# A change to a kernel

A Trainium2 kernel in raw Bass for eight cores. Each change is traced through the code before it is run; then its result is given, and at the end why.

## The inputs

From the reference program:

~~~python
D_MODEL = 1024
BATCH = 8
SEQ = 2048
DEPTH = 1
DEC_BATCH = 32
DEC_SEQ = 32
PAST_LEN = 4096
CHUNK = 64
D_CONV = D_MODEL
D_POOL = D_MODEL
CONV_W = 3
POOL_WINDOWS = (2, 4, 8, 16)
N_POOL_GROUPS = len(POOL_WINDOWS)
POOL_GW = D_POOL // N_POOL_GROUPS
POOL_HIST = max(POOL_WINDOWS) - 1
PLE_DIM = 256
N_IN_COLS = 4 * D_CONV + 2 * D_POOL + 2 * D_MODEL
EPS = 1e-6
kernel_name = "gated_conv_pool_streaming_encoder_step"
def setup_inputs(seed: int = 0) -> dict:
    key = jax.random.key(seed)
    ks = jax.random.split(key, 20)
    f32 = jnp.float32
    nrm = lambda k, shape, scale: jax.random.normal(k, shape, f32) * scale
    return {
        "x_prompt": nrm(ks[0], (BATCH, SEQ, D_MODEL), 1.0),
        "x_sample": nrm(ks[1], (DEC_BATCH, DEC_SEQ, D_MODEL), 1.0),
        "p_prompt": nrm(ks[2], (DEPTH, BATCH, SEQ, PLE_DIM), 1.0),
        "p_sample": nrm(ks[3], (DEPTH, DEC_BATCH, DEC_SEQ, PLE_DIM), 1.0),
        "cache_conv": nrm(ks[4], (DEPTH, DEC_BATCH, CONV_W - 1, D_CONV), 1.0),
        "state_pool": nrm(ks[5], (DEPTH, DEC_BATCH, POOL_HIST, D_POOL), 1.0),
        "g_pre": 1.0 + nrm(ks[6], (DEPTH, D_MODEL), 0.05),
        "w_in": nrm(ks[7], (DEPTH, D_MODEL, N_IN_COLS), D_MODEL ** -0.5),
        "conv_w": nrm(ks[8], (DEPTH, CONV_W, D_CONV), CONV_W ** -0.5),
        "conv_b": nrm(ks[9], (DEPTH, D_CONV), 0.02),
        "w_grp": nrm(ks[10], (DEPTH, N_POOL_GROUPS, POOL_GW, POOL_GW), POOL_GW ** -0.5),
        "pool_scale": 1.0 + nrm(ks[11], (DEPTH, D_POOL), 0.05),
        "w_a_out": nrm(ks[12], (DEPTH, D_CONV, D_MODEL), D_CONV ** -0.5),
        "w_b_out": nrm(ks[13], (DEPTH, D_POOL, D_MODEL), D_POOL ** -0.5),
        "w_o": nrm(ks[14], (DEPTH, D_MODEL, D_MODEL), D_MODEL ** -0.5),
        "g_post": 1.0 + nrm(ks[15], (DEPTH, D_MODEL), 0.05),
        "w_ple": nrm(ks[16], (DEPTH, PLE_DIM, D_MODEL), PLE_DIM ** -0.5),
        "w_pgate": nrm(ks[17], (DEPTH, D_MODEL, D_MODEL), D_MODEL ** -0.5),
    }
~~~

## The kernel

This version passes the check below. Parts that the changes do not touch are left out, as marked.

~~~python
from contextlib import ExitStack
import numpy as np
import concourse.bass as bass
import concourse.mybir as mybir
from concourse.bass_utils import run_bass_kernel_spmd
F32 = mybir.dt.float32
BF16 = mybir.dt.bfloat16
AF = mybir.ActivationFunctionType
ALU = mybir.AluOpType
ENGS = ('pe', 'act', 'dve', 'pool', 'sp')
N_CORES = 8
D = 1024
EPS = 1e-6
WINS = (2, 4, 8, 16)
S_XA, S_BA, S_CA, S_ZA, S_XB, S_ZB, S_GA, S_GB = range(8)
SECS = (S_XA, S_CA, S_BA, S_ZA, S_ZB)
LAT = 0.12
DMA_RATE = ((0.0, 0.36), (4.4, 0.20), (7.0, 0.33), (46.0, 0.30))
DMA_LEAD = 1.3
SW_LEAD = 2.3
DMA_START = 2.6
DMA_TAIL = 0.7
MM = 0.2157
def dma_rate(t):
    return [r for t0, r in DMA_RATE if t0 <= t + 1e-9][-1]
def mm_us(n):
    return n / 2400.0 + 0.0025
def act_us(n, ptrs=0):
    return 0.19 + n / 1200.0 + 0.09 * ptrs
def dve_us(n):
    return 0.16 + n / 960.0
def chain_us(n):
    return 0.31 + n / 960.0
def pool_us(n):
    return 0.25 + n * 0.00205
class Region:
    __slots__ = ('name', 'lastw', 'since')
    def __init__(self, name):
        self.name = name
        self.lastw = []
        self.since = []
class Slot:
    __slots__ = ('ap', 'gate', 'owner', 'past', 'name')
    def __init__(self, ap, name, gate=()):
        self.ap = ap
        self.name = name
        self.gate = list(gate)
        self.owner = None
        self.past = []
class Buf:
    __slots__ = ('pools', 'slot', 'left', 'every', 'reg')
    def __init__(self, pools, name):
        self.pools = pools
        self.slot = None
        self.left = 0
        self.every = []
        self.reg = Region(name)
    @property
    def ap(self):
        return self.slot.ap
class Op:
    __slots__ = ('eng', 'emit', 'dur', 'key', 'deps', 'opens', 'bufs', 'dma', 'sem', 'users', 'missing',
                 'ready', 'done', 'at', 'clk', 'know', 'waits', 'tag', 'seq', 'hold', 'out')
class Plan:
    def __init__(self):
        self.all = []
        self.now = 0.0
        self.seqs = {}
        self.filler = None
        self.filler_until = 0.0
    def op(self, eng, emit, dur, key, ins=(), outs=(), opens=(), dma=None, sem=None, after=(), tag='', seq=None, hold=0.0, out=False):
        o = Op()
        o.eng, o.emit, o.dur, o.key, o.dma, o.sem, o.tag = eng, emit, dur, key, dma, sem, tag
        o.opens = list(opens)
        o.users, o.missing, o.ready, o.done, o.at = [], 0, 0.0, None, None
        o.clk, o.know, o.waits = None, None, None
        o.hold = hold
        o.out = out
        o.seq = None
# ... lines 80 to 123 left out
        def arrive(o):
            ready[o.eng].append(o)
            ready[o.eng].sort(key=lambda z: z.key)
# ... lines 127 to 197 left out
        def ring_next():
            heads = [r for r in rings.values() if r and r[0][0] <= dma_t + 1e-9]
            nxt = [r[0][0] for r in rings.values() if r and r[0][0] > dma_t + 1e-9]
            if heads:
                rate = dma_rate(dma_t) / len(heads)
                return min([dma_t + r[0][1] / rate for r in heads] + nxt + [t0 for t0, _ in DMA_RATE if t0 > dma_t + 1e-9])
            return min(nxt) if nxt else None
# ... lines 205 to 257 left out
        every.sort(key=lambda o: (o.at, pos[id(o)]))
# ... lines 259 to 287 left out
    def out_sems(self):
        last = {}
        for o in self.order['sp']:
            if o.out:
                last[o.sem] = o.at
        return sorted(last, key=last.get)
    def emit_all(self, nc, stack):
        sems = {c: stack.enter_context(nc.semaphore("s_" + c)) for c in self.cnt}
        block = stack.enter_context(nc.Block())
        names = {'pe': 'tensor', 'act': 'scalar', 'dve': 'vector', 'pool': 'gpsimd', 'sp': 'sync'}
        for eng in ENGS:
            def body(e, eng=eng):
                for o in self.order[eng]:
                    for c, v in o.waits:
                        e.wait_ge(sems[c], v)
                    sem = sems[o.clk[0]]
                    inc = 16 if o.dma is not None else 1
                    o.emit(e, lambda ins, sem=sem, inc=inc: ins.then_inc(sem, inc))
                if eng == 'sp':
                    for c in self.out_sems():
                        e.wait_ge(sems[c], self.cnt[c])
# ... lines 309 to 312 left out
def build_program():
    nc = bass.Bass("TRN2", target_bir_lowering=False)
    def din(name, shape):
        return nc.dram_tensor(name, shape, F32, kind="ExternalInput").ap()
    def dout(name, shape):
        return nc.dram_tensor(name, shape, F32, kind="ExternalOutput").ap()
# ... lines 319 to 322 left out
    g_pre = din("g_pre", [1, D])
# ... lines 324 to 334 left out
    wfold = nc.dram_tensor("wfold", [8 * 128, D], BF16, kind="Internal").ap()
    P = Plan()
    OP = P.op
    st = ExitStack()
    with st:
        def sb(name, shape, dt):
            return st.enter_context(nc.sbuf_tensor(name, shape, dt))
        def pool(name, n, shape, dt):
            return [Slot(sb(f"{name}{i}", shape, dt), f"{name}{i}") for i in range(n)]
        ident_b = sb("ident_b", [128, 128], BF16)
# ... lines 345 to 351 left out
        invcnt = sb("invcnt", [128, 4, 16], F32)
# ... lines 353 to 370 left out
        def f32slots(t, n, name, gate=()):
            v = t[:].bitcast(F32)
            return [Slot(v[:, i * 1024:(i + 1) * 1024], f"{name}{i}", gate) for i in range(n)]
        banks = [Slot(st.enter_context(nc.psum_tensor(f"ps{b}", [128, 512], F32)), f"ps{b}") for b in range(8)]
        p_w = [Slot(sb(f"w{i}", [128, 8, 128], BF16), f"w{i}") for i in range(6)]
        mview = mT_[:].rearrange("p (n k c) -> p n k c", n=9, k=8)
        p_wm = [Slot(mview[:, i, :, :], f"wm{i}") for i in range(9)]
        p_wh = []
        p_hq = [Slot(t[:, jj, 0:1024], f"hq{n}{jj}") for n, t in enumerate((vT, qT)) for jj in (6, 7)]
# ... lines 380 to 388 left out
        p_hb = pool("hb", 3, [128, D], BF16)
        p_x1T = pool("x1T", 2, [128, 8, 128], BF16)
        p_pT = pool("pT", 4, [128, 2, 128], BF16)
        R = {}
        def res(name):
            if name not in R:
                R[name] = Region(name)
            return R[name]
        def bank():
            return Buf([banks], "bank")
        idf = Buf([p_s], "idf")
        def f_idf(e, d):
            d(e.memset(idf.ap[:, 0:128], 1.0))
        OP('pool', f_idf, 0.2, -30.9, opens=[idf], tag='idf')
        def f_idf2(e, d):
            d(e.affine_select(out=idf.ap[:, 128:256], in_=idf.ap[:, 0:128], pattern=[[-1, 128]],
                              compare_op=ALU.is_equal, fill=0.0, base=0, channel_multiplier=1))
        OP('pool', f_idf2, 0.3, -30.8, ins=[idf], outs=[idf], tag='idf2')
        OP('dve', lambda e, d: d(e.tensor_copy(out=ident_b[:], in_=idf.ap[:, 128:256])), 0.3, -49.0, ins=[idf], outs=[res("ident")], tag='ident')
        OP('dve', lambda e, d: d(e.memset(ones[0:1, :], 1.0)), 0.1, -47.0, outs=[res("ones")], tag='ones')
        def f_c(e, d):
            e.memset(epsc[:], EPS)
            d(e.memset(mhalf[:], -0.5))
        OP('dve', f_c, 0.2, -49.5, outs=[res("consts")], tag='consts')
        OP('dve', lambda e, d: d(e.memset(stats[:], 0.0)), 0.3, -48.0, outs=[res("stats0")], tag='stats')
        OP('act', lambda e, d: d(e.activation(out=stats[:, 16, 7:8], in_=mhalf[:, 0:1], func=AF.Silu)), 1.6, -40.0,
           ins=[res("consts"), res("stats0")], outs=[res("warm_act")], tag='act0')
        grow = vT_[:].bitcast(F32)[:, 0:1024]
        r_vreg = res("vT_reg")
        wb = bank()
        def warm(n):
            def f(e, d):
                ins = None
                for _ in range(n):
                    ins = e.matmul(wb.ap[:, 0:128], lhsT=ident_b[:], rhs=ident_b[:], start=True, stop=True)
                d(ins)
            return f
        P.filler_dep = OP('pe', warm(4), 0.45, -35.0, ins=[res("ident")], opens=[wb], tag='warm')
        P.filler, P.filler_buf, P.filler_until = warm(4), wb, 12.5
        halves = []
        for half in range(2):
            info = Blk()
            info.half = half
            info.blocks = []
            for b in range(2 if half == 0 else 3):
                k = Blk()
                k.half, k.b = half, b
                k.samp = b == 2
                k.N = 128 if k.samp else 512
                k.rel = b * 512
                k.tok = 2048 if k.samp else half * 1024 + b * 512
                k.tiles = []
                for t in range(k.N // 128):
                    tl = Blk()
                    tl.blk = k
                    tl.rel = k.rel + t * 128
                    tl.row = k.tok + t * 128
                    tl.gi = tl.row // 128
                    k.tiles.append(tl)
                info.blocks.append(k)
            info.tiles = [t for k in info.blocks for t in k.tiles]
            halves.append(info)
        H1, H2 = halves
        def hreg(tl):
            return res(f"h_{tl.gi}")
        def areg(name, j, k):
            return res(f"{name}_{j}_{k.half}_{k.b}")
        T0 = 11.0
        PU = 6 * 8 * MM
        SU = 6 * 8 * mm_us(128)
        T_P1 = [T0, 0.0]
        T_P2 = [T0 + 16 * PU + 4 * 1.8, 0.0]
        T_P1[1] = T_P2[0] + 16 * 4 * 8 * MM
        P3U = 2 * 8 * MM * 2 + 4 * MM
        T_P2[1] = T_P1[1] + 8 * (2 * PU + SU) + 8 * P3U + 8 * 0.4
        T_P3 = T_P2[1] + 8 * 4 * 8 * (2 * MM + mm_us(128))
        norm_ops = []
        early_tr = []
        def norm(tl, key, key_load, pe_tr, load_after=(), hbs=None, hold=0.0, loaded=None, ev='dve'):
            gi = tl.gi
            half = tl.blk.half
            hb = Buf(hbs or [p_hb], f"hb{gi}")
            pk = -60.0 + gi if gi < 8 else key + 0.3
            if loaded is not None:
                x, o = loaded
            else:
                x = Buf([p_x], f"x{gi}")
                o = OP('sp', lambda e, d: d(e.dma_start(out=x.ap, in_=xd[tl.row:tl.row + 128, :])), 0.42, key_load, opens=[x], dma=0.524,
                       after=load_after, tag=f'ldx{gi}', seq='x' if gi < 8 else None)
            tl.load = o
            OP('act', lambda e, d: d(e.activation(out=hb.ap[:], in_=x.ap, func=AF.Square, accum_out=stats[:, gi, 0:1])), 1.25, key + 0.1, hold=hold,
               ins=[x, res("stats0")], outs=[res(f"st0_{gi}")], opens=[hb], tag=f'sq{gi}')
            OP('act', lambda e, d: d(e.activation(out=stats[:, gi, 1:2], in_=stats[:, gi, 0:1], func=AF.Identity, bias=epsc[:, 0:1], scale=1.0 / D)),
               0.39, key + 0.2, ins=[res(f"st0_{gi}"), res("consts")], outs=[res(f"st1_{gi}")], tag=f'ms{gi}')
            tl.pow = OP('pool', lambda e, d: d(e.tensor_tensor(out=stats[:, gi, 2:3], in0=stats[:, gi, 1:2], in1=mhalf[:, 0:1], op=ALU.pow)),
               0.57, pk, ins=[res(f"st1_{gi}"), res("consts")], outs=[res(f"st2_{gi}")], tag=f'pow{gi}')
            cols = ((0, 512), (512, 1024)) if gi == 0 else ((0, 1024),)
            for c0, c1 in cols:
                o = OP('dve', lambda e, d, c0=c0, c1=c1: d(e.scalar_tensor_tensor(
                    out=hb.ap[:, c0:c1], in0=x.ap[:, c0:c1], scalar=stats[:, gi, 2:3],
                    in1=gbc[:, c0:c1], op0=ALU.mult, op1=ALU.mult)),
                    dve_us(c1 - c0), key + 0.4 + 0.0001 * c0, ins=[x, res(f"st2_{gi}")] + [res(f"gbc{h}") for h in range(c0 // 512, c1 // 512)], outs=[hb], tag=f'hb{gi}')
                norm_ops.append(o)
            hv = hT[half]
            if pe_tr:
                tb = bank()
                def f_tr(e, d):
                    ins = None
                    bv = tb.ap[:].bitcast(BF16)
                    for k in range(8):
                        ins = e.transpose(out=bv[:, k * 128:(k + 1) * 128], in_=hb.ap[:, k * 128:(k + 1) * 128], identity=ident_b[:])
                    d(ins)
                o = OP('pe', f_tr, 0.6, key + 0.5, ins=[hb, res("ident")], opens=[tb], tag=f'tr{gi}')
                tl.done_r = hreg(tl)
                if ev == 'act':
                    OP('act', lambda e, d: d(e.copy(out=hv[:, :, tl.rel:tl.rel + 128], in_=tb.ap[:].bitcast(BF16).rearrange("p (k c) -> p k c", k=8))),
                       0.9, key + 0.6, ins=[tb], outs=[hreg(tl)], tag=f'ev{gi}')
                else:
                    OP('dve', lambda e, d: d(e.tensor_copy(out=hv[:, :, tl.rel:tl.rel + 128], in_=tb.ap[:].bitcast(BF16).rearrange("p (k c) -> p k c", k=8))),
                       0.7, key + 0.6, ins=[tb], outs=[hreg(tl)], tag=f'ev{gi}')
                if hbs is not None:
                    early_tr.append(o)
            else:
                o = OP('sp', lambda e, d: d(e.dma_start_transpose(out=hv[:, :, tl.rel:tl.rel + 128], in_=hb.ap[:])), 1.7, key + 0.5,
                       ins=[hb], outs=[hreg(tl)], dma=0.45, sem=f"htr{gi % 4}", tag=f'dtr{gi}')
                if hbs is not None:
                    early_tr.append(o)
        def blkw(t, b):
            return t[b * 128:(b + 1) * 128, :].rearrange("p (k c) -> p k c", k=8)
        def load_w(src, key, pools, name, after=(), rd=(), mb=0.524):
            w = Buf(pools, name)
            w_op = OP('pool', lambda e, d: d(e.dma_start(out=w.ap[:], in_=src)), 0.56, key, ins=list(rd), opens=[w], dma=mb, after=after, tag=name, seq='w')
            return w, w_op
        pe_hist = []
        def group(key, bk, N, parts, w, act, ins, opens, tag):
            def f(e, d):
                ins_ = None
                for kk in range(8):
                    ins_ = e.matmul(bk.ap[:, parts[0]:parts[1]], lhsT=w.ap[:, kk, :], rhs=act(kk), start=(kk == 0), stop=(kk == 7))
                d(ins_)
            o = OP('pe', f, 8 * mm_us(N), key, ins=ins, outs=([] if opens else [bk]), opens=([bk] if opens else []), tag=tag)
            pe_hist.append(o)
            return o
        def kview(ap, k):
            if k.samp:
                return ap[:, 0:128].rearrange("p (s c) -> p s c", s=4)
            return ap[:, 0:k.N]
        def tview(t, j, k):
            if k.samp:
                return t[:, j, k.rel:k.rel + 128].rearrange("p (s c) -> p s c", s=4)
            return t[:, j, k.rel:k.rel + k.N]
        def win(ap, k, off, lo, hi):
            if k.samp:
                return ap[:, 0:4 * (off + 32)].rearrange("p (s c) -> p s c", s=4)[:, :, lo:hi]
            return ap[:, lo:hi]
        def p1_groups(j, k, ws, key, tilewise, gs):
            N = k.N
            hv = hT[k.half]
            bks = [bank() for _ in gs]
            gops = []
            if tilewise:
                for n in tilewise:
                    end = min([c for c in tilewise if c > n] + [len(k.tiles)])
                    for i, g in enumerate(gs):
                        c0, c1 = n * 128, end * 128
                        go = group(key + 1.73 * max(i, n) + 0.1 * n + 0.01 * i, bks[i], c1 - c0, (c0, c1), ws[g],
                                   lambda kk, c0=c0, c1=c1: hv[:, kk, k.rel + c0:k.rel + c1], [ws[g]] + [hreg(t) for t in k.tiles[n:end]], n == 0, f'p1t_{j}_{k.rel // 128}_{g}_{n}')
                        gops.append(go)
            else:
                for i, g in enumerate(gs):
                    gops.append(group(key + 8 * mm_us(N) * i, bks[i], N, (0, N), ws[g], lambda kk: hv[:, kk, k.rel:k.rel + N],
                                      [ws[g]] + [hreg(t) for t in k.tiles], True, f'p1_{k.half}_{j}_{k.b}_{g}'))
            return bks, gops
        def p1_conv(j, k, ws, key, tilewise):
            N = k.N
            Es = 32 if k.samp else N
            (b_xa, b_ca, b_ba, b_za), gops = p1_groups(j, k, ws, key, tilewise, (0, 1, 2, 3))
            cw = lambda t: sml[:, j, t:t + 1]
            sm = res("sml")
            g8 = 8 * mm_us(N)
            ke = key + g8
            U = Buf([p_U], "U")
            tu = res(f"tu{j}")
            if k.samp:
                OP('dve', lambda e, d: d(e.tensor_copy(out=win(U.ap, k, 2, 0, 2), in_=hist[:, j, 0:8].rearrange("p (s c) -> p s c", s=4))),
                   0.16, ke, ins=[res("hist")], opens=[U], after=[gops[0]], tag='uin')
            else:
                OP('dve', lambda e, d: d(e.tensor_copy(out=U.ap[:, 0:2], in_=tails[:, j, 0:2])), 0.16, ke, ins=[tu], opens=[U], after=[gops[0]], tag='uin')
            xa = Buf([p_A], "xa")
            OP('act', lambda e, d: d(e.copy(out=kview(xa.ap, k), in_=kview(b_xa.ap, k))), act_us(N), ke + 0.01, ins=[b_xa], opens=[xa], tag='xa')
            OP('dve', lambda e, d: d(e.tensor_tensor(out=win(U.ap, k, 2, 2, 2 + Es), in0=kview(b_ca.ap, k), in1=kview(xa.ap, k), op=ALU.mult)),
               chain_us(N), ke + g8, ins=[b_ca, xa], outs=[U], tag='u')
            if k.samp:
                OP('dve', lambda e, d: d(e.tensor_copy(out=tails[:, j, 2:10].rearrange("p (s c) -> p s c", s=4), in_=win(U.ap, k, 2, 32, 34))),
                   0.2, ke + 6 * g8, ins=[U, res("tsu")], outs=[res(f"tsu{j}")], tag='uout')
            else:
                OP('dve', lambda e, d: d(e.tensor_copy(out=tails[:, j, 0:2], in_=U.ap[:, N:N + 2])), 0.16, ke + g8 + 0.01, ins=[U], outs=[tu], tag='uout')
            c = Buf([p_B], "c")
            cv = lambda: kview(c.ap, k)
            OP('act', lambda e, d: d(e.activation(out=cv(), in_=win(U.ap, k, 2, 2, 2 + Es), func=AF.Identity, bias=cw(3), scale=cw(2))),
               act_us(N, 2), ke + g8 + 0.02, ins=[U, sm], opens=[c], tag='c0')
            OP('dve', lambda e, d: d(e.scalar_tensor_tensor(out=cv(), in0=win(U.ap, k, 2, 1, 1 + Es), scalar=cw(1), in1=cv(), op0=ALU.mult, op1=ALU.add)),
               chain_us(N), ke + g8 + 0.03, ins=[U, sm, c], outs=[c], tag='c1')
            OP('dve', lambda e, d: d(e.scalar_tensor_tensor(out=cv(), in0=win(U.ap, k, 2, 0, Es), scalar=cw(0), in1=cv(), op0=ALU.mult, op1=ALU.add)),
               chain_us(N), ke + g8 + 0.04, ins=[U, sm, c], outs=[c], tag='c2')
            OP('dve', lambda e, d: d(e.tensor_tensor(out=cv(), in0=kview(b_ba.ap, k), in1=cv(), op=ALU.mult)),
               chain_us(N), ke + 2 * g8 + 0.05, ins=[b_ba, c], outs=[c], tag='c3')
            sz = Buf([p_sz], "sz")
            OP('act', lambda e, d: d(e.activation(out=kview(sz.ap, k), in_=kview(b_za.ap, k), func=AF.Silu)), act_us(N), ke + 3 * g8,
               ins=[b_za], opens=[sz], tag='sza')
            OP('dve', lambda e, d: d(e.tensor_tensor(out=tview(vT, j, k), in0=cv(), in1=kview(sz.ap, k), op=ALU.mult)),
               chain_us(N), ke + 3 * g8 + 0.1, ins=[c, sz, r_vreg], outs=[areg("v", j, k)], after=early_tr if j >= 6 and k.half == 0 else (), tag='v')
        def p1_pool(j, k, ws, key):
            N = k.N
            Es = 32 if k.samp else N
            jp = j // 2
            W = WINS[jp]
# ... lines 606 to 608 left out
            X = Buf([p_X], "X")
# ... lines 610 to 615 left out
            E = 16 + Es
# ... lines 617 to 626 left out
                def f(e, d, cur=cur, nxt=nxt, nlo=nlo, w=w):
                    d(e.tensor_tensor(out=win(nxt.ap, k, 16, nlo, E), in0=win(cur.ap, k, 16, nlo, E), in1=win(cur.ap, k, 16, nlo - w, E - w), op=ALU.add))
# ... lines 629 to 632 left out
            if first:
                fx = Buf([p_sg], "fx")
                OP('dve', lambda e, d: d(e.tensor_tensor(out=fx.ap[:, 0:16], in0=sw.ap[:, 16:32], in1=invcnt[:, jp, :], op=ALU.mult)), 0.2,
                   ke + 1.79, ins=[sw, res("invcnt")], opens=[fx], tag='fx')
            OP('dve', lambda e, d: d(e.scalar_tensor_tensor(out=win(sw.ap, k, 16, 16, E), in0=win(sw.ap, k, 16, 16, E), scalar=1.0 / W,
                                                             in1=win(X.ap, k, 16, 16, E), op0=ALU.mult, op1=ALU.subtract)),
# ... lines 639 to 642 left out
            OP('dve', lambda e, d: d(e.scalar_tensor_tensor(out=tview(qT, j, k), in0=win(sw.ap, k, 16, 16, E), scalar=sml[:, j, 4:5], in1=kview(zb.ap, k),
                                                             op0=ALU.mult, op1=ALU.mult)),
               dve_us(N), ke + 1.9, ins=[sw, zb, res("sml")], outs=[areg("q", j, k)], after=early_tr if j >= 6 and k.half == 0 else (), tag='q2')
        def fold(jp, wt, ws, key):
            for c in range(2):
                w = ws[c]
                for hh in range(2):
                    bk = bank()
                    def f(e, d, bk=bk, c=c, hh=hh):
                        ins = None
                        for i in range(4):
                            kk = 4 * hh + i
                            for cb in range(2):
                                ins = e.matmul(bk.ap[:, i * 128:(i + 1) * 128], lhsT=wt[cb].ap[:, kk, :], rhs=wgrp[:, jp, cb, c * 128:(c + 1) * 128],
                                               start=(cb == 0), stop=(cb == 1))
                        d(ins)
                    OP('pe', f, 8 * mm_us(128), key + 0.45 * (2 * c + hh), ins=list(wt) + [res(f"wgrp{jp}")], opens=[bk], tag=f'fold{jp}')
                    OP('act' if hh else 'dve', (lambda e, d, bk=bk, hh=hh, w=w: d(e.copy(out=w.ap[:, 4 * hh:4 * hh + 4, :], in_=bk.ap[:].rearrange("p (k c) -> p k c", k=4)))) if hh else
                       (lambda e, d, bk=bk, hh=hh, w=w: d(e.tensor_copy(out=w.ap[:, 4 * hh:4 * hh + 4, :], in_=bk.ap[:].rearrange("p (k c) -> p k c", k=4)))),
                       act_us(512) if hh else dve_us(512), key - 30.0 + 0.45 * (2 * c + hh), ins=[bk], outs=[w], tag='foldev')
                j = 2 * jp + c
                OP('sp', lambda e, d, w=w, j=j: d(e.dma_start(out=wfold[j * 128:(j + 1) * 128, :].rearrange("p (k c) -> p k c", k=8), in_=w.ap[:])), 0.42, key + 4.0,
                   ins=[w], outs=[res(f"wfold{j}")], dma=0.26, sem=f"stwf{j % 2}", tag=f'stwf{j}')
        def hist_fold(key):
            bk = bank()
            OP('dve', lambda e, d: d(e.tensor_copy(out=hist16[:], in_=hist[:, :, 8:68])), 0.7, key - 1.0, ins=[res("hist")], outs=[res("hist16")], tag='hist16')
            def f(e, d):
                ins = None
                for j in range(8):
                    jp, c = j // 2, j % 2
                    for cb in range(2):
                        ins = e.matmul(bk.ap[:, j * 60:(j + 1) * 60], lhsT=wgrp[:, jp, cb, c * 128:(c + 1) * 128], rhs=hist16[:, 2 * jp + cb, :],
                                       start=(cb == 0), stop=(cb == 1))
                d(ins)
            OP('pe', f, 1.0, key, ins=[res("hist16")] + [res(f"wgrp{g}") for g in range(4)], opens=[bk], tag='histf')
            OP('dve', lambda e, d: d(e.tensor_copy(out=hist[:, :, 8:68], in_=bk.ap[:, 0:480].rearrange("p (j c) -> p j c", j=8))), 0.7, key + 1.0,
               ins=[bk, res("hist16")], outs=[res("histf")], tag='histev')
        def raw_xb(j, w, key):
            bk = bank()
            def f(e, d):
                ins = None
                for kk in range(8):
                    ins = e.matmul(bk.ap[:, 0:75].rearrange("p (s c) -> p s c", s=5), lhsT=w.ap[:, kk, :],
                                   rhs=hT[1][:, kk, 992:1152].rearrange("p (s c) -> p s c", s=5)[:, :, 17:32], start=(kk == 0), stop=(kk == 7))
                d(ins)
            OP('pe', f, 0.42, key, ins=[w] + [hreg(t) for t in H2.tiles[7:]], opens=[bk], tag=f'raw{j}')
            OP('dve', lambda e, d: d(e.tensor_copy(out=tails[:, j, 10:85], in_=bk.ap[:, 0:75])), 0.25, key + 2.0, ins=[bk, res("tsx")], outs=[res(f"tsx{j}")], tag='rawev')
        p2_last = [None]
        def p2_unit(j, k, ws, key, gate_m):
            N = k.N
            others = [kb for kb in halves[k.half].blocks if kb is not k] if (k.half, j) != (1, 7) else []
            hv = hT[k.half]
            g8 = 8 * mm_us(N) + sum(8 * mm_us(kb.N) for kb in others)
            key = key + sum(8 * mm_us(kb.N) * (1 if others else 4) for kb in halves[k.half].blocks[:k.b])
            bks = [bank() for _ in range(4)]
            srcs = [(lambda kk: hv[:, kk, k.rel:k.rel + N], [hreg(t) for t in k.tiles])] * 2 + [
                (lambda kk: vT[:, kk, k.rel:k.rel + N], [areg("v", jj, k) for jj in range(8)]),
                (lambda kk: qT[:, kk, k.rel:k.rel + N], [areg("q", jj, k) for jj in range(8)])]
            for g, (act, rr) in enumerate(srcs):
                o = group(key + g8 * g, bks[g], N, (0, N), ws[g], act, [ws[g]] + rr, True, f'p2_{k.half}_{j}_{k.b}_{g}')
                (k.p2h if g < 2 else k.p2v).append(o)
            ke = key + 8 * mm_us(N)
            tt = []
            for g in range(2):
                t = Buf([p_A if g == 0 else p_B], "t")
                tt.append(t)
                OP('act', lambda e, d, t=t, g=g: d(e.activation(out=t.ap[:, 0:N], in_=bks[g].ap[:, 0:N], func=AF.Tanh, scale=0.5)), act_us(N), ke + g8 * g,
                   ins=[bks[g]], opens=[t], tag='tanh')
            for g in range(2):
                OP('dve', lambda e, d, g=g: d(e.scalar_tensor_tensor(out=tt[g].ap[:, 0:N], in0=tt[g].ap[:, 0:N], scalar=1.0, in1=bks[2 + g].ap[:, 0:N],
                                                                    op0=ALU.add, op1=ALU.mult)),
                   chain_us(N), ke + g8 * (2 + g), ins=[tt[g], bks[2 + g]], outs=[tt[g]], tag='gate')
            OP('pool', lambda e, d: d(e.tensor_tensor(out=mT[:, j, k.rel:k.rel + N], in0=tt[0].ap[:, 0:N], in1=tt[1].ap[:, 0:N], op=ALU.add)),
               pool_us(N), ke + g8 * 3 + 0.8, ins=tt, outs=[areg("m", j, k)], after=gate_m, tag='m')
        def p3_tile(tl, key, bigx, big, step, pe_tr, last):
            gi = tl.gi
            k = tl.blk
            pT = Buf([p_pT], "pT")
            OP('pool', lambda e, d: d(e.dma_start(out=pT.ap[:], in_=pd[gi * 128:(gi + 1) * 128, :].rearrange("p (k c) -> p k c", k=2))), 0.56, key - 8.0,
               opens=[pT], dma=0.13, tag=f'ldp{gi}')
            x = Buf(bigx, "xr")
            OP('sp', lambda e, d: d(e.dma_start(out=x.ap, in_=xd[tl.row:tl.row + 128, :])), 0.42, key - 8.0, opens=[x], dma=0.524, tag=f'ldxr{gi}')
            ob = [bank(), bank()]
            hb = Buf([p_hb], "x1b")
            ow = Buf(big, "ow")
            for h in range(2):
                def f(e, d, h=h):
                    ins = None
                    for kk in range(8):
                        ins = e.matmul(ob[h].ap[:], lhsT=mT[:, kk, tl.rel:tl.rel + 128], rhs=wo[:, kk, h * 512:(h + 1) * 512], start=(kk == 0), stop=(kk == 7))
                    d(ins)
# ... lines 734 to 755 left out
            if pe_tr:
                tb = bank()
                def f_tr(e, d):
                    ins = None
                    bv = tb.ap[:].bitcast(BF16)
                    for kk in range(8):
                        ins = e.transpose(out=bv[:, kk * 128:(kk + 1) * 128], in_=hb.ap[:, kk * 128:(kk + 1) * 128], identity=ident_b[:])
                    d(ins)
                OP('pe', f_tr, 0.6, key - 4.0, ins=[hb, res("ident")], opens=[tb], tag='x1tr')
                OP('dve', lambda e, d: d(e.tensor_copy(out=x1T.ap[:], in_=tb.ap[:].bitcast(BF16).rearrange("p (k c) -> p k c", k=8))), 0.7, key - 4.0,
                   ins=[tb], opens=[x1T], tag='x1ev')
            else:
                OP('sp', lambda e, d: d(e.dma_start_transpose(out=x1T.ap[:], in_=hb.ap[:])), 1.7, key + 5.0, ins=[hb], opens=[x1T], dma=0.45, tag=f'dtx{gi}')
            pieces = ((0, 256), (256, 512), (512, 768), (768, 896), (896, 1024)) if last else ((0, 512), (512, 1024))
            for h, (c0, c1) in enumerate(pieces):
                sl = slice(c0, c1)
                n = c1 - c0
                bg, be = bank(), bank()
                def f_g(e, d, bg=bg, sl=sl, n=n):
                    ins = None
                    for kk in range(8):
                        ins = e.matmul(bg.ap[:, 0:n], lhsT=x1T.ap[:, kk, :], rhs=wpg[:, kk, sl], start=(kk == 0), stop=(kk == 7))
                    d(ins)
                def f_e(e, d, be=be, sl=sl, n=n):
                    ins = None
                    for kk in range(2):
                        ins = e.matmul(be.ap[:, 0:n], lhsT=pT.ap[:, kk, :], rhs=wple[:, kk, sl], start=(kk == 0), stop=(kk == 1))
                    d(ins)
                og = []
                if not last:
                    og.append(OP('pe', f_g, 8 * mm_us(n), key + step + 0.2 + 0.2 * h, ins=[x1T] + [res(f"wpg{m}") for m in range(8)], opens=[bg], tag=f'g{gi}'))
                OP('pe', f_e, 2 * mm_us(n), key + step + 0.3 + 0.2 * h - (3.0 if last else 0.0), ins=[pT, res("wple")], opens=[be], after=og + (x1_ops if last else []), tag=f'e{gi}')
                if last:
                    OP('pe', f_g, 8 * mm_us(n), key + step + 0.2 + 0.2 * h, ins=[x1T] + [res(f"wpg{m}") for m in range(8)], opens=[bg], tag=f'g{gi}')
                sg = Buf([p_sg, p_A] if last else [p_sg], "sg")
                yr = Region("y") if last else owh[h]
                ke = key + step + 2.0 + (1.1 if last else 2.2) * h
                OP('act', lambda e, d, bg=bg, sg=sg, n=n: d(e.activation(out=sg.ap[:, 0:n], in_=bg.ap[:, 0:n], func=AF.Tanh, scale=0.5)), act_us(n), ke, ins=[bg], opens=[sg], tag='sig')
                OP('dve', lambda e, d, be=be, sg=sg, n=n: d(e.scalar_tensor_tensor(out=sg.ap[:, 0:n], in0=sg.ap[:, 0:n], scalar=1.0, in1=be.ap[:, 0:n], op0=ALU.add, op1=ALU.mult)),
                   dve_us(n), ke + 0.5, ins=[be, sg], outs=[sg], tag='eg')
                eng = 'dve' if last else 'pool'
                OP(eng, lambda e, d, sl=sl, sg=sg, n=n: d(e.tensor_tensor(out=ow.ap[:, sl], in0=sg.ap[:, 0:n], in1=ow.ap[:, sl], op=ALU.add)),
                   (dve_us(n) if eng == 'dve' else pool_us(n)), ke + 0.8, ins=[sg, ow, owh[c0 // 512]], outs=[yr], tag='y')
                if last:
                    OP('sp', lambda e, d, sl=sl: d(e.dma_start(out=yd[tl.row:tl.row + 128, sl], in_=ow.ap[:, sl])), 0.42, ke + 1.0,
                       ins=[ow, yr], dma=0.00052 * n, sem=f"st{h}_{gi}", out=True, tag=f'sty{gi}')
            if not last:
                OP('sp', lambda e, d: d(e.dma_start(out=yd[tl.row:tl.row + 128, :], in_=ow.ap)), 0.42, key + step + 5.0, ins=[ow, owh[0], owh[1]], dma=0.524,
                   sem=f"st_{gi % 4}", out=True, tag=f'sty{gi}')
        x0 = Buf([p_x], "x0")
        x0_load = OP('sp', lambda e, d: d(e.dma_start(out=x0.ap, in_=xd[0:128, :])), 0.42, -39.5, opens=[x0], dma=0.524, tag='ldx0', seq='x')
        OP('sp', lambda e, d: d(e.dma_start(out=grow[0:1, :], in_=g_pre[0:1, :])), 0.4, -39.0, outs=[r_vreg], dma=0.02, sem="ld_g", tag='ldg', seq='x')
        gb = [bank(), bank()]
        for h in range(2):
            OP('pe', lambda e, d, h=h: d(e.matmul(gb[h].ap[:], lhsT=ones[0:1, :], rhs=grow[0:1, h * 512:(h + 1) * 512], start=True, stop=True)),
               1.7, -30.0 + h, ins=[res("ones"), r_vreg], opens=[gb[h]], tag='gbc_mm')
            OP('dve', lambda e, d, h=h: d(e.tensor_copy(out=gbc[:, h * 512:(h + 1) * 512], in_=gb[h].ap[:])), dve_us(512), -29.0 + h,
               ins=[gb[h]], outs=[res(f"gbc{h}")], tag='gbc_cp')
        for n, tl in enumerate(H1.tiles[:5]):
            norm(tl, -20.0 + n, -38.0 + n + (1.0 if n else -1.5), True, loaded=(x0, x0_load) if n == 0 else None, ev='act', hbs=[p_hb, p_hq] if n > 2 else None)
        def f_t0(e, d):
            e.memset(ptail[:], 0.0)
            d(e.memset(tails[:], 0.0))
        OP('pool', f_t0, 0.85, -18.0, after=[H1.tiles[1].pow], outs=[res(f"tu{j}") for j in range(8)] + [res(f"tx{j}") for j in range(8)] + [res("tsu"), res("tsx")], tag='tails0')
        def f_inv(e, d):
            ins = None
            for g, W in enumerate(WINS):
                ins = e.memset(invcnt[:, g, W - 1:16], 1.0 / W)
                for t in range(W - 1):
                    ins = e.memset(invcnt[:, g, t:t + 1], 1.0 / (t + 1))
            d(ins)
        OP('pool', f_inv, 1.1, 8.0, after=[H1.tiles[2].pow], outs=[res("invcnt")], tag='invcnt')
        OP('sp', lambda e, d: d(e.dma_start(out=sml[:], in_=sm5.rearrange("p (j c) -> p j c", j=8))), 0.4, -33.0, outs=[res("sml")], dma=0.3, sem="ld_sml", tag='ldsml', seq='x')
        OP('dve', lambda e, d: d(e.tensor_copy(out=stats[:, 16, 1:2], in_=wb.ap[:, 0:1])), 0.2, -10.5, ins=[wb, H1.tiles[3].done_r], outs=[res("warm_out")], tag='warm_out')
        wins = {}
        w_ops = {}
        def load_secs(half, j, key, pools, secs, after=()):
            ws = wins.setdefault((half, 1, j), [None] * 6)
            for g in secs:
                ws[g], w_ops[(half, j, g)] = load_w(blkw(w_in, SECS[g] * 8 + j), key + 1.5 * g, pools, f'w{half}{j}{g}', after)
        def load_wt(jp, key, pools, after=()):
            wt = []
            wf = [Buf(pools, f'wf{jp}{c}') for c in range(2)]
            for cb in range(2):
                w, o = load_w(w_xbt[(2 * jp + cb) * 128:(2 * jp + cb + 1) * 128, :].rearrange("p (k c) -> p k c", k=8), key + 0.1 * cb, pools, f't{jp}{cb}', after)
                wt.append(w)
            o = OP('pool', lambda e, d: d(e.dma_start(out=wgrp[:, jp, :, :], in_=w_grp[jp * 256:(jp + 1) * 256, :].rearrange("(k p) c -> p k c", k=2))), 0.6,
                   key + 0.3, outs=[res(f"wgrp{jp}")], opens=wf, dma=0.26, sem=f"ld_wgrp{jp}", tag='ldwgrp', seq='w')
            return wt, wf
        def load_p2(half, j, key, pools):
            ws = []
            for g, src in enumerate((blkw(w_in, S_GA * 8 + j), blkw(w_in, S_GB * 8 + j), blkw(w_a_out, j), blkw(w_b_out, j))):
                w, o = load_w(src, key + 1.5 * g, pools, f'v{half}{j}{g}')
                ws.append(w)
            wins[(half, 2, j)] = ws
            return o
        FU = 4 * 8 * mm_us(128)
        G8 = 8 * MM
        def h2_norms(j, kj):
            for n in {2: (), 3: (0, 1), 4: (2, 3), 5: (4, 5), 6: (6, 7), 7: (8,)}[j]:
                norm(H2.tiles[n], kj + 5.0 + 8.0 * (n % 2), kj - 10.0 + 8.0 * (n % 2), False, load_after=[w_ops[(0, j, 4)]], hold=4.0)
        load_secs(0, 0, -32.0, [p_w, p_wm], (0, 1, 2, 3), [H1.tiles[1].load])
        load_secs(0, 1, -22.0, [p_w, p_wm], (0, 1, 2, 3))
        for n, tl in enumerate(H1.tiles[5:]):
            norm(tl, -10.0 + n, -32.0 + n, True, hbs=[p_hq, p_hb], load_after=[w_ops[(0, 1, 1)]], ev='act')
        wt, wf = load_wt(0, -14.0, [p_w, p_wm], [H1.tiles[5].load])
        load_secs(0, 0, -13.0, [p_w, p_wm], (4,))
        load_secs(0, 1, -12.0, [p_w, p_wm], (4,))
        kp = T_P1[0]
        b0 = H1.blocks[0]
        parts = []
        for lo, hi in ((4, 5), (5, 8)):
            k = Blk()
            k.half, k.b, k.samp, k.N, k.rel, k.tiles = 0, 1, False, (hi - lo) * 128, lo * 128, H1.tiles[lo:hi]
            parts.append(k)
        p1_conv(0, b0, wins[(0, 1, 0)], kp, (0, 1, 2, 3))
# ... lines 872 to 878 left out
        for j in range(2):
            wins[(0, 1, j)][5] = wf[j]
            for k in H1.blocks:
                p1_pool(j, k, wins[(0, 1, j)], kp + FU + (2 * j + k.b) * 2 * G8)
        for jp in range(1, 4):
            kp = T_P1[0] + jp * (4 * PU + FU)
            pools = [p_w, p_wm] if jp < 3 else [p_wm, p_w]
            wt, wf = load_wt(jp, (kp - 42.0) if jp > 1 else -8.0, pools)
            for j in (2 * jp, 2 * jp + 1):
                kj = kp + FU + (j % 2) * 2 * PU
                load_secs(0, j, (kj - 40.0) if j > 2 else -6.0, pools, (0, 1, 2, 3, 4))
            fold(jp, wt, wf, kp - 4.0)
            for j in (2 * jp, 2 * jp + 1):
# ... lines 892 to 908 left out
        for name, dst, src, nk in (("wo", wo, w_o, 8), ("wpg", wpg, w_pgate, 8)):
# ... lines 910 to 957 left out
        for n, tl in enumerate(H2.tiles):
# ... lines 959 to 962 left out
_NC_CACHE = {}
def kernel(x_prompt, x_sample, p_prompt, p_sample, cache_conv, state_pool, g_pre, w_in, conv_w, conv_b,
           w_grp, pool_scale, w_a_out, w_b_out, w_o, g_post, w_ple, w_pgate):
    f = lambda a: np.ascontiguousarray(np.asarray(a, dtype=np.float32))
# ... lines 967 to 997 left out
~~~

## The check

Each version is built for the chip and then run in the instruction-level simulator with its race detector on. The run must end, and the outputs must be finite and agree with the reference within bounds. A version can fail by a data race, a semaphore race, a deadlock, NaN or inf, wrong values, a read of memory that it has not written, or a refusal by the build. The simulator fills memory that was never written with NaN and refuses most reads of bytes that still belong to an earlier tile. The race detector takes semaphore waits and drains, with what follows from them, as order. Queue order serves between TensorE's matmuls and transposes, except in the row-tile case below; on another engine it does not order a compute instruction's write after an earlier compute instruction's read, whatever the distance. It also counts as data races, when nothing orders them, two engines on one PSUM bank and 32-partition quadrant, reads included; two matmuls from different row tiles of one tiling mode into one bank and quadrant; and two Pool instructions in which different Q7 cores both read or both write the same 16 partitions, the cores being counted from each operand's start partition. A wait on an engine's compute instruction covers its earlier compute instructions. Most reads of SBUF or PSUM bytes last written under another tensor's name are refused, padding included.

## Change 1, to the kernel above

~~~diff
--- before.py
+++ after.py
@@ -418,10 +418,8 @@
         wb = bank()
         def warm(n):
             def f(e, d):
-                ins = None
-                for _ in range(n):
-                    ins = e.matmul(wb.ap[:, 0:128], lhsT=ident_b[:], rhs=ident_b[:], start=True, stop=True)
-                d(ins)
+                d(e.matmul(wb.ap[:, 0:n * 128].rearrange("p (a c) -> p a c", a=n), lhsT=ident_b[:], rhs=ident_b[:].unsqueeze(1).broadcast_to([128, n, 128]),
+                           start=True, stop=True))
             return f
         P.filler_dep = OP('pe', warm(4), 0.45, -35.0, ins=[res("ident")], opens=[wb], tag='warm')
         P.filler, P.filler_buf, P.filler_until = warm(4), wb, 12.5
@@ -451,6 +449,8 @@
         H1, H2 = halves
         def hreg(tl):
             return res(f"h_{tl.gi}")
+        def hregs(tiles):
+            return [hreg(t) for t in tiles] + [res(f'hx{t.gi}') for t in tiles if t.gi < 8]
         def areg(name, j, k):
             return res(f"{name}_{j}_{k.half}_{k.b}")
         T0 = 11.0
@@ -464,7 +464,7 @@
         T_P3 = T_P2[1] + 8 * 4 * 8 * (2 * MM + mm_us(128))
         norm_ops = []
         early_tr = []
-        def norm(tl, key, key_load, pe_tr, load_after=(), hbs=None, hold=0.0, loaded=None, ev='dve'):
+        def norm(tl, key, key_load, pe_tr, load_after=(), hbs=None, hold=0.0, loaded=None):
             gi = tl.gi
             half = tl.blk.half
             hb = Buf(hbs or [p_hb], f"hb{gi}")
@@ -500,12 +500,13 @@
                     d(ins)
                 o = OP('pe', f_tr, 0.6, key + 0.5, ins=[hb, res("ident")], opens=[tb], tag=f'tr{gi}')
                 tl.done_r = hreg(tl)
-                if ev == 'act':
-                    OP('act', lambda e, d: d(e.copy(out=hv[:, :, tl.rel:tl.rel + 128], in_=tb.ap[:].bitcast(BF16).rearrange("p (k c) -> p k c", k=8))),
-                       0.9, key + 0.6, ins=[tb], outs=[hreg(tl)], tag=f'ev{gi}')
-                else:
-                    OP('dve', lambda e, d: d(e.tensor_copy(out=hv[:, :, tl.rel:tl.rel + 128], in_=tb.ap[:].bitcast(BF16).rearrange("p (k c) -> p k c", k=8))),
-                       0.7, key + 0.6, ins=[tb], outs=[hreg(tl)], tag=f'ev{gi}')
+                for h, eng in enumerate(('act', 'dve')):
+                    src = lambda h=h: tb.ap[:].bitcast(BF16).rearrange("p (k c) -> p k c", k=8)[:, 4 * h:4 * h + 4, :]
+                    dst = hv[:, 4 * h:4 * h + 4, tl.rel:tl.rel + 128]
+                    if eng == 'act':
+                        OP('act', lambda e, d, src=src, dst=dst: d(e.copy(out=dst, in_=src())), 0.5, key + 0.6, ins=[tb], outs=[hreg(tl) if h == 0 else res(f'hx{gi}')], tag=f'ev{gi}')
+                    else:
+                        OP('dve', lambda e, d, src=src, dst=dst: d(e.tensor_copy(out=dst, in_=src())), 0.42, key + 0.6, ins=[tb], outs=[hreg(tl) if h == 0 else res(f'hx{gi}')], tag=f'ev{gi}')
                 if hbs is not None:
                     early_tr.append(o)
             else:
@@ -552,12 +553,12 @@
                     for i, g in enumerate(gs):
                         c0, c1 = n * 128, end * 128
                         go = group(key + 1.73 * max(i, n) + 0.1 * n + 0.01 * i, bks[i], c1 - c0, (c0, c1), ws[g],
-                                   lambda kk, c0=c0, c1=c1: hv[:, kk, k.rel + c0:k.rel + c1], [ws[g]] + [hreg(t) for t in k.tiles[n:end]], n == 0, f'p1t_{j}_{k.rel // 128}_{g}_{n}')
+                                   lambda kk, c0=c0, c1=c1: hv[:, kk, k.rel + c0:k.rel + c1], [ws[g]] + hregs(k.tiles[n:end]), n == 0, f'p1t_{j}_{k.rel // 128}_{g}_{n}')
                         gops.append(go)
             else:
                 for i, g in enumerate(gs):
                     gops.append(group(key + 8 * mm_us(N) * i, bks[i], N, (0, N), ws[g], lambda kk: hv[:, kk, k.rel:k.rel + N],
-                                      [ws[g]] + [hreg(t) for t in k.tiles], True, f'p1_{k.half}_{j}_{k.b}_{g}'))
+                                      [ws[g]] + hregs(k.tiles), True, f'p1_{k.half}_{j}_{k.b}_{g}'))
             return bks, gops
         def p1_conv(j, k, ws, key, tilewise):
             N = k.N
@@ -662,7 +663,7 @@
                        act_us(512) if hh else dve_us(512), key - 30.0 + 0.45 * (2 * c + hh), ins=[bk], outs=[w], tag='foldev')
                 j = 2 * jp + c
                 OP('sp', lambda e, d, w=w, j=j: d(e.dma_start(out=wfold[j * 128:(j + 1) * 128, :].rearrange("p (k c) -> p k c", k=8), in_=w.ap[:])), 0.42, key + 4.0,
-                   ins=[w], outs=[res(f"wfold{j}")], dma=0.26, sem=f"stwf{j % 2}", tag=f'stwf{j}')
+                   ins=[w], outs=[res(f"wfold{j}")], dma=0.26, sem=f"stwf{j}", tag=f'stwf{j}')
         def hist_fold(key):
             bk = bank()
             OP('dve', lambda e, d: d(e.tensor_copy(out=hist16[:], in_=hist[:, :, 8:68])), 0.7, key - 1.0, ins=[res("hist")], outs=[res("hist16")], tag='hist16')
@@ -685,7 +686,7 @@
                     ins = e.matmul(bk.ap[:, 0:75].rearrange("p (s c) -> p s c", s=5), lhsT=w.ap[:, kk, :],
                                    rhs=hT[1][:, kk, 992:1152].rearrange("p (s c) -> p s c", s=5)[:, :, 17:32], start=(kk == 0), stop=(kk == 7))
                 d(ins)
-            OP('pe', f, 0.42, key, ins=[w] + [hreg(t) for t in H2.tiles[7:]], opens=[bk], tag=f'raw{j}')
+            OP('pe', f, 0.42, key, ins=[w] + hregs(H2.tiles[7:]), opens=[bk], tag=f'raw{j}')
             OP('dve', lambda e, d: d(e.tensor_copy(out=tails[:, j, 10:85], in_=bk.ap[:, 0:75])), 0.25, key + 2.0, ins=[bk, res("tsx")], outs=[res(f"tsx{j}")], tag='rawev')
         p2_last = [None]
         def p2_unit(j, k, ws, key, gate_m):
@@ -695,7 +696,7 @@
             g8 = 8 * mm_us(N) + sum(8 * mm_us(kb.N) for kb in others)
             key = key + sum(8 * mm_us(kb.N) * (1 if others else 4) for kb in halves[k.half].blocks[:k.b])
             bks = [bank() for _ in range(4)]
-            srcs = [(lambda kk: hv[:, kk, k.rel:k.rel + N], [hreg(t) for t in k.tiles])] * 2 + [
+            srcs = [(lambda kk: hv[:, kk, k.rel:k.rel + N], hregs(k.tiles))] * 2 + [
                 (lambda kk: vT[:, kk, k.rel:k.rel + N], [areg("v", jj, k) for jj in range(8)]),
                 (lambda kk: qT[:, kk, k.rel:k.rel + N], [areg("q", jj, k) for jj in range(8)])]
             for g, (act, rr) in enumerate(srcs):
@@ -793,7 +794,7 @@
                 OP('act', lambda e, d, bg=bg, sg=sg, n=n: d(e.activation(out=sg.ap[:, 0:n], in_=bg.ap[:, 0:n], func=AF.Tanh, scale=0.5)), act_us(n), ke, ins=[bg], opens=[sg], tag='sig')
                 OP('dve', lambda e, d, be=be, sg=sg, n=n: d(e.scalar_tensor_tensor(out=sg.ap[:, 0:n], in0=sg.ap[:, 0:n], scalar=1.0, in1=be.ap[:, 0:n], op0=ALU.add, op1=ALU.mult)),
                    dve_us(n), ke + 0.5, ins=[be, sg], outs=[sg], tag='eg')
-                eng = 'dve' if last else 'pool'
+                eng = 'dve' if gi >= 14 else 'pool'
                 OP(eng, lambda e, d, sl=sl, sg=sg, n=n: d(e.tensor_tensor(out=ow.ap[:, sl], in0=sg.ap[:, 0:n], in1=ow.ap[:, sl], op=ALU.add)),
                    (dve_us(n) if eng == 'dve' else pool_us(n)), ke + 0.8, ins=[sg, ow, owh[c0 // 512]], outs=[yr], tag='y')
                 if last:
@@ -803,8 +804,8 @@
                 OP('sp', lambda e, d: d(e.dma_start(out=yd[tl.row:tl.row + 128, :], in_=ow.ap)), 0.42, key + step + 5.0, ins=[ow, owh[0], owh[1]], dma=0.524,
                    sem=f"st_{gi % 4}", out=True, tag=f'sty{gi}')
         x0 = Buf([p_x], "x0")
+        OP('sp', lambda e, d: d(e.dma_start(out=grow[0:1, :], in_=g_pre[0:1, :])), 0.4, -39.8, outs=[r_vreg], dma=0.02, sem="ld_g", tag='ldg', seq='x')
         x0_load = OP('sp', lambda e, d: d(e.dma_start(out=x0.ap, in_=xd[0:128, :])), 0.42, -39.5, opens=[x0], dma=0.524, tag='ldx0', seq='x')
-        OP('sp', lambda e, d: d(e.dma_start(out=grow[0:1, :], in_=g_pre[0:1, :])), 0.4, -39.0, outs=[r_vreg], dma=0.02, sem="ld_g", tag='ldg', seq='x')
         gb = [bank(), bank()]
         for h in range(2):
             OP('pe', lambda e, d, h=h: d(e.matmul(gb[h].ap[:], lhsT=ones[0:1, :], rhs=grow[0:1, h * 512:(h + 1) * 512], start=True, stop=True)),
@@ -812,11 +813,11 @@
             OP('dve', lambda e, d, h=h: d(e.tensor_copy(out=gbc[:, h * 512:(h + 1) * 512], in_=gb[h].ap[:])), dve_us(512), -29.0 + h,
                ins=[gb[h]], outs=[res(f"gbc{h}")], tag='gbc_cp')
         for n, tl in enumerate(H1.tiles[:5]):
-            norm(tl, -20.0 + n, -38.0 + n + (1.0 if n else -1.5), True, loaded=(x0, x0_load) if n == 0 else None, ev='act', hbs=[p_hb, p_hq] if n > 2 else None)
+            norm(tl, -20.0 + n, -38.0 + n + (1.0 if n else -1.5), True, loaded=(x0, x0_load) if n == 0 else None, hbs=[p_hb, p_hq] if n > 2 else None)
         def f_t0(e, d):
             e.memset(ptail[:], 0.0)
             d(e.memset(tails[:], 0.0))
-        OP('pool', f_t0, 0.85, -18.0, after=[H1.tiles[1].pow], outs=[res(f"tu{j}") for j in range(8)] + [res(f"tx{j}") for j in range(8)] + [res("tsu"), res("tsx")], tag='tails0')
+        OP('pool', f_t0, 0.85, -30.0, outs=[res(f"tu{j}") for j in range(8)] + [res(f"tx{j}") for j in range(8)] + [res("tsu"), res("tsx")], tag='tails0')
         def f_inv(e, d):
             ins = None
             for g, W in enumerate(WINS):
@@ -824,7 +825,7 @@
                 for t in range(W - 1):
                     ins = e.memset(invcnt[:, g, t:t + 1], 1.0 / (t + 1))
             d(ins)
-        OP('pool', f_inv, 1.1, 8.0, after=[H1.tiles[2].pow], outs=[res("invcnt")], tag='invcnt')
+        OP('pool', f_inv, 1.1, -29.0, outs=[res("invcnt")], tag='invcnt')
         OP('sp', lambda e, d: d(e.dma_start(out=sml[:], in_=sm5.rearrange("p (j c) -> p j c", j=8))), 0.4, -33.0, outs=[res("sml")], dma=0.3, sem="ld_sml", tag='ldsml', seq='x')
         OP('dve', lambda e, d: d(e.tensor_copy(out=stats[:, 16, 1:2], in_=wb.ap[:, 0:1])), 0.2, -10.5, ins=[wb, H1.tiles[3].done_r], outs=[res("warm_out")], tag='warm_out')
         wins = {}
@@ -854,10 +855,10 @@
         def h2_norms(j, kj):
             for n in {2: (), 3: (0, 1), 4: (2, 3), 5: (4, 5), 6: (6, 7), 7: (8,)}[j]:
                 norm(H2.tiles[n], kj + 5.0 + 8.0 * (n % 2), kj - 10.0 + 8.0 * (n % 2), False, load_after=[w_ops[(0, j, 4)]], hold=4.0)
-        load_secs(0, 0, -32.0, [p_w, p_wm], (0, 1, 2, 3), [H1.tiles[1].load])
+        load_secs(0, 0, -32.0, [p_w, p_wm], (0, 1, 2, 3))
         load_secs(0, 1, -22.0, [p_w, p_wm], (0, 1, 2, 3))
         for n, tl in enumerate(H1.tiles[5:]):
-            norm(tl, -10.0 + n, -32.0 + n, True, hbs=[p_hq, p_hb], load_after=[w_ops[(0, 1, 1)]], ev='act')
+            norm(tl, -10.0 + n, -32.0 + n, True, hbs=[p_hq, p_hb], load_after=[w_ops[(0, 0, 3)]])
         wt, wf = load_wt(0, -14.0, [p_w, p_wm], [H1.tiles[5].load])
         load_secs(0, 0, -13.0, [p_w, p_wm], (4,))
         load_secs(0, 1, -12.0, [p_w, p_wm], (4,))
~~~

### Trace

1. Hunks in order.
- `warm`: four 128-column matmuls into `wb[:, 0:128]` become one matmul into `wb[:, 0:512]`, with `rhs` a step-0 broadcast of `ident_b`.
- `hregs`: new list, `h_{gi}` plus `hx{gi}` for `gi < 8`.
- `norm`: the parameter `ev` is removed.
- Evacuation of `tb`: one ScalarE copy becomes a ScalarE copy of chunks 0:4 (region `h_{gi}`) and a VectorE copy of chunks 4:8 (region `hx{gi}`).
- `p1_groups` (twice): the inputs use `hregs`.
- `fold`: semaphore `stwf{j % 2}` becomes `stwf{j}`.
- `raw_xb`, `p2_unit`: the inputs use `hregs`.
- `p3_tile`: the `y` add runs on VectorE for `gi >= 14`.
- The `ldg` DMA moves ahead of `ldx0` on SP.
- First `norm` loop: `ev` is dropped.
- `tails0` and `invcnt`: earlier keys, `after` removed.
- `load_secs(0, 0, ...)`: `after` removed. Tiles 5 to 7 load after `w_ops[(0, 0, 3)]`.

2. `warm(4)`. The output is 4 × 128 = 512 fp32 columns, which is 2048 bytes per partition and fills `ps{b}` of shape `[128, 512]`. One matmul into one bank is legal. The `rhs` pattern is partition, [0, 4], [1, 128]. Dim 0 steps one row and the later dims stay inside the 128-element row of `ident_b`. `ident_b` is written by `ident`, and `ins=[res("ident")]` orders the matmul after it. `start=True, stop=True` overwrites. `warm_out` reads column 0 with `ins=[wb, ...]`, and that column is written. On a step-0 moving operand the Trainium skill does not say, so a refusal by the build stays a small open risk.

3. Geometry of `tb`. `tb = bank()` is one `[128, 512]` fp32 tensor, 2 KiB per partition. `bitcast(BF16)` gives 1024 elements. The rearrange with `k=8` gives chunks of 128 bf16, or 256 bytes. `f_tr` writes chunk k at bytes 256k to 256k+255, for k = 0 to 7, on all 128 partitions.
- h = 0: ScalarE reads `[:, 0:4, :]`, bytes 0 to 1023.
- h = 1: VectorE reads `[:, 4:8, :]`, bytes 1024 to 2047.
Both reads lie in the same bank and cover all four quadrants. The bytes are disjoint and all are written.

4. Is the pair illegal when unordered? The check counts as a data race "two engines on one PSUM bank and 32-partition quadrant, reads included". The Trainium skill, "PSUM — Partial Sum Buffer", reports that a ScalarE read against a VectorE read on one bank and quadrant raises the collision error, whether the columns are shared or disjoint. Disjoint halves therefore do not excuse the pair. A semaphore order between the two copies is required.

5. Do the declared dependencies give that order?
- ScalarE: `ins=[tb], outs=[hreg(tl) ...]`, key `key + 0.6`.
- VectorE: `ins=[tb], outs=[... res(f'hx{gi}')]`, the same key.
Both depend on `tr{gi}`, which has `opens=[tb]`. Neither lists `tb` in `outs`, neither has an `after`, and the two output regions have different names. `Region` holds `lastw` and `since`, a last writer and the accessors since. No printed argument makes one reader of `tb` depend on the other. The body of `Plan.op` (lines 80 to 123) and the wait assignment (lines 259 to 287) are left out, so a special rule for bank readers can be neither shown nor excluded.

6. Can order arrive by another path? For gi = 0 the chain is `sq0`, `ms0` (ScalarE), `pow0` (Pool), `hb0` twice (VectorE), `tr0` (PE), then both `ev0`.
- What the VectorE `ev0` knows of ScalarE comes from waits made by VectorE up to that point. These include the waits on `pow0` or `sq0` for `hb0`, the wait on PE for `tr0`, and waits on `pow1` or `sq1` for `hb1` if that op is queued earlier.
- Such a wait covers ScalarE's `ev0` only if `ev0` precedes the awaited `sq` or `ms` in the ScalarE queue.
- `ready` is sorted by key. The VectorE `ev0` has key -19.4, `hb1` has -18.6, and `ev0` is ready as soon as `tr0` ends. An `hb` op placed before it was ready before `tr0` ended, so its ScalarE producers precede ScalarE's `ev0`.
- In the other direction, ScalarE's `ev0` waits on `tr0`, which follows `hb0` but precedes the VectorE `ev0`. ScalarE's other early ops (`sq`, `ms`) wait on loads, `consts`, `stats0` and `hb` slot gates, and none of these follows the VectorE `ev0` at that time.
The pair for tile 0 is left unordered. The same pair exists for gi = 4 (key -15.4) and gi = 7 (key -7.4), eight pairs in all, and every one would need an accidental order for the run to be clean.

7. Consumers of `hT[0]`. `p1_groups` and `p2_unit` add `hx{gi}` for tiles 0 to 7, which are exactly the tiles called with `pe_tr` true. H2 tiles have gi 8 to 16 and use the DMA transpose. For them `hregs` adds nothing, so `raw_xb` is unchanged. Chunks 4:8 are written before the matmuls with kk = 4 to 7 read them. Release of `tb` counts both readers through `ins=[tb]`. Other users of `hreg` may sit in the omitted lines, for example the gates of `p_wh`. Those cannot be checked.

8. `stwf{j}`. There are eight semaphores in place of two, each with one increment of 16 and waits at 16. No two DMAs share a count, which removes a risk. Six more is a small growth.

9. `y` on VectorE for gi 14 to 16. The operands `sg` and `ow` are SBUF fp32 and the instruction is `tensor_tensor`. The op lists `ins=[sg, ow, owh[c0 // 512]]` and `outs=[yr]`. The store lists `ins=[ow, owh[0], owh[1]]`, so it depends on both adds on whichever engine runs them. The neighbour `eg` writes `sg` on the same engine, and `sg` is in `ins`. How same-engine waits are emitted lies in omitted lines.

10. `ldg` first. It has its own semaphore `ld_g`, `outs=[r_vreg]`, and `gbc_mm` names `r_vreg` in `ins`. `x0` is ordered by `opens=[x0]`. Neither relies on SP issue order.

11. `tails0` and `invcnt`. The removed `after` edges pointed at `pow1` and `pow2`, which touch `stats` and `mhalf` only. The memsets write `ptail`, `tails` and `invcnt`. Their users name `tu{j}`, `tx{j}`, `tsu`, `tsx` or `invcnt` in `ins` or `outs`. The Pool neighbours `idf`, `idf2` and `pow` touch other tensors, and all start at partition 0, so each core keeps its own 16 partitions.

12. Load edges. `w_ops[(0, 0, 3)]` is set by `load_secs(0, 0, ..., (0, 1, 2, 3))` before its use. The eight weight buffers fit in 6 + 9 slots. The edge from weights to x loads forms no cycle, because weight (0,0,3) now waits on no x load.

13. Weighing. Steps 7 to 12 close on declared regions. The broadcast operand of step 2 could be refused at build, but no rule shown forbids it. The fault that follows from the printed lines is in steps 3 to 6: ScalarE and VectorE both read bank `tb` on all quadrants with no edge between them, first at tile 0, early in the run. The forecast is a PSUM bank conflict reported as a data race. A pass would need a serialising rule in the omitted planner lines.

Verdict before the run: it fails with a data race (chance of passing: 9 in 100).

### Result

The version failed with a data race.

~~~text
PsumBankConflict: PSUM bank conflict (core 0): DVE READ(ps3) and the earlier Activation READ(ps3) both use PSUM bank 3, partitions 0-31, and nothing orders them: the earlier instruction is Activation instruction #5 and engine DVE is only synchronized with Activation instructions through #3.
Prior Instruction I-5129 : ACT TensorCopy out=[dt.bfloat16@hA_set:[[8192, 128], [1024, 4], [1, 128]]] in=[dt.bfloat16@ps3_set:[[1024, 128], [1, 512]]]  update:S[s_act]++1
Current Instruction I-6180 : DVE TensorCopy out=[dt.bfloat16@hA_set+4096:[[8192, 128], [1024, 4], [1, 128]]] in=[dt.bfloat16@ps3_set+512:[[1024, 128], [1, 512]]]  update:S[s_dve]++1
~~~

## Trying a fix

Steps 3 to 6 found it: Activation #5 and the DVE copy at `ps3_set+512`, `hA_set+4096`, are tile 0's halves, with DVE synchronized only through #3. A repair can order the two readers; naming `hreg(tl)` as a DVE input does so for all eight tiles.

~~~diff
--- before.py
+++ after.py
@@ -507,5 +507,5 @@
                         OP('act', lambda e, d, src=src, dst=dst: d(e.copy(out=dst, in_=src())), 0.5, key + 0.6, ins=[tb], outs=[hreg(tl) if h == 0 else res(f'hx{gi}')], tag=f'ev{gi}')
                     else:
-                        OP('dve', lambda e, d, src=src, dst=dst: d(e.tensor_copy(out=dst, in_=src())), 0.42, key + 0.6, ins=[tb], outs=[hreg(tl) if h == 0 else res(f'hx{gi}')], tag=f'ev{gi}')
+                        OP('dve', lambda e, d, src=src, dst=dst: d(e.tensor_copy(out=dst, in_=src())), 0.42, key + 0.6, ins=[tb, hreg(tl)], outs=[hreg(tl) if h == 0 else res(f'hx{gi}')], tag=f'ev{gi}')
                 if hbs is not None:
                     early_tr.append(o)
~~~

The ScalarE copy is created first and is the last writer of `h_{gi}`, so the VectorE copy now waits for its completion before reading the bank. No cycle arises, because the ScalarE half needs only `tb`, and no bank or semaphore is added. Both readers still hold `tb`. The remaining risk is a second fault behind this early one: the broadcast in `warm`, the moved loads, or a use of `hT[0]` in left-out lines that names only `h_{gi}`. Chance of passing: 84 in 100.

The patched version passed the check.

The pass confirms that naming `hreg(tl)` as a DVE input orders the VectorE read after the ScalarE read, which cures the fault; it was not run on a chip. That the input becomes a wait rested on left-out planner lines. The split over two engines stays, but the overlap of the two halves is given up. Giving each half its own `bank()`, with four transposes in each, would keep the overlap and use one bank more; that variant was not run.

## Why change 1 failed

The deciding rule is that two engines may not access one bank and quadrant unordered, reads included, even on disjoint columns. The check states it, and so does the Trainium skill, "PSUM — Partial Sum Buffer". Before the change `tb` had a single reader, ordered after `tr{gi}` by `ins=[tb]`.

A chip would be harmed when the reads overlap (not run): the page reports `PSUM_COLLISION`, status 1004, and mostly wrong data for colliding readers.

The trace in hindsight. Steps 3 to 6 decided the case, and their conclusion holds. Step 9 is too broad: the store with `ins=[ow, owh[0], owh[1]]` stands under `if not last`, while a `last` tile stores each piece with `ins=[ow, yr]`, which still depends on that piece's add.

The result settles step 5's doubt: the omitted planner lines did not order this pair. The broadcast `rhs` of step 2 builds and stays in the patched version. The trace named no second fault, and the run of the patched version showed none.

Steps 5, 6, 7 and 9 rested on left-out planner lines. Step 8's count of eight rested on a left-out call, since the printed calls of `fold` cover `jp` 1 to 3 only. Step 11's "all start at partition 0" rested on unprinted shapes, and the readers of `ptail` are also unprinted.

To carry over. When a change splits the evacuation of a PSUM tile between ScalarE and VectorE, check whether both parts lie in one 2 KiB bank and 32-partition quadrant. If they do, look for an edge between the two readers, because a shared dependency on the producer and disjoint columns do not order them.
